# A change to a kernel

A Trainium2 kernel in Tile. Each change is traced through the code before it is run; then its result is given, and at the end why.

## The inputs

From the reference program:

~~~python
D_MODEL = 1024
BATCH = 1
SEQ = 1024
DEPTH = 1
MIX_WIDTH = D_MODEL
RWKV_WIDTH = MIX_WIDTH // 2
RWKV_HEAD = 64
RWKV_HEADS = RWKV_WIDTH // RWKV_HEAD
DECAY_LORA = 64
ICLR_LORA = 64
VMIX_LORA = 32
MLA_WIDTH = MIX_WIDTH - RWKV_WIDTH
MLA_V_HEAD = 64
MLA_HEADS = MLA_WIDTH // MLA_V_HEAD
MLA_NOPE = 64
MLA_ROPE = 32
Q_LORA = 384
KV_LORA = 256
ROPE_THETA = 10000.0
Q_BLOCK = 128
NORM_EPS = 1e-6
GN_EPS = 64e-5
SHIFT_WIDTH = 3 * RWKV_WIDTH + DECAY_LORA + ICLR_LORA
O_GR = SHIFT_WIDTH
O_CQ = O_GR + RWKV_WIDTH
O_CKV = O_CQ + Q_LORA
O_KR = O_CKV + KV_LORA
O_GM = O_KR + MLA_ROPE
IN_WIDTH = O_GM + MLA_WIDTH
kernel_name = 'hymba_rwkv7_mla_adaln_block'
_first_inputs = setup_inputs
~~~

The reference program's inputs, by name, type and shape:

~~~text
x: float32 [1, 1024, 1024]
c: float32 [1, 1024]
positions: int32 [1, 1024]
norm_g: float32 [1, 1024]
w_ada: float32 [1, 1024, 3072]
b_ada: float32 [1, 3072]
w_in: float32 [1, 1024, 3360]
w_vmix_down: float32 [0, 1024, 32]
mu_shift: float32 [1, 1664]
mu_vmix: float32 [0, 32]
w0: float32 [1, 512]
w_decay_up: float32 [1, 64, 512]
a0: float32 [1, 512]
w_iclr_up: float32 [1, 64, 512]
v0: float32 [0, 512]
w_vmix_up: float32 [0, 32, 512]
k_k: float32 [1, 512]
k_a: float32 [1, 512]
r_k: float32 [1, 8, 64]
lnx_w: float32 [1, 512]
lnx_b: float32 [1, 512]
q_norm_g: float32 [1, 384]
kv_norm_g: float32 [1, 256]
w_uq: float32 [1, 384, 768]
w_ukv: float32 [1, 256, 1024]
w_out: float32 [1, 1024, 1024]
final_g: float32 [1024]
~~~

## The kernel

This version passes the check below. Parts that the changes do not touch are left out, as marked.

~~~python
import math
from contextlib import ExitStack, contextmanager
import numpy as np
import concourse.bass as bass
import concourse.tile as tile
from concourse import mybir
from concourse._compat import with_exitstack
F32 = mybir.dt.float32
F32R = mybir.dt.float32r
BF16 = mybir.dt.bfloat16
I32 = mybir.dt.int32
AF = mybir.ActivationFunctionType
ALU = mybir.AluOpType
AX = mybir.AxisListType
PSUM = bass.MemoryType.PSUM
DRAM = bass.MemoryType.DRAM
P = 128
S = 1024
D = 1024
NK = D // P
HALF = 512
H = 8
NP = 4
RW = 512
C = 64
NC_ = S // C
O_LORA = 1536
O_GR = 1664
O_CQ = 2176
O_CKV = 2560
O_KR = 2816
O_GM = 2848
EPS = 1e-6
GN_EPS = 64e-5
KAPPA = math.exp(-0.5)
PRIO = 3000
QUICK = 30
BKR = 6
BV = 4
CB = {"GA": 10, "rq": 3, "KB": 2, "ST": 2, "N": 1}
AHEAD = 3
WRAW = 2
PREP = (0, 1, 2, 3, 4, 5, 7)
PROD = (8, 9, 13, 14)
TURN = (2, 3, 4, 5)
TMAT = (11, 13)
STEPS = (16, 16, 24, 24, 24, 24, 24, 24, 24, 24, 9)
RATE = (2.3, 2.3, 2, 2, 2, 2, 2, 2, 1.7, 0.7, 1)
SCALE = 96 ** -0.5
_COLS = [("c", 8), ("norm_g", 8), ("b_shift", 8), ("b_scale", 8), ("mu", 13), ("a0", 4), ("k_k", 4),
         ("k_a", 4), ("r_k", 4), ("lnx_w", 8), ("lnx_b", 8), ("q_g", 3), ("kv_g", 2),
         ("inv", 1), ("sgn", 1), ("hs_a", 1), ("hs_b", 1), ("ones", 1), ("pw", 1)]
_COL = {}
for _n, _k in _COLS:
    _COL[_n] = sum(k for _, k in _COLS[: len(_COL)])
NCOL = sum(k for _, k in _COLS)
_CST = [("ident", 128), ("blk", 128), ("cum", 128), ("m_a", 128), ("m_b", 128), ("caus", 128)]
_CS = {}
for _n, _k in _CST:
    _CS[_n] = (sum(k for _, k in _CST[: len(_CS)]), _k)
NCST = sum(k for _, k in _CST)
@with_exitstack
def hymba_kernel(ctx: ExitStack, tc: tile.TileContext, x, pos, cols, cst, winit, w_ada, b_gate, w_in, w_lora, w0,
                 w_uqn, w_uqr, w_k, w_v, w_out, final_g, out, dbg=None):
    nc = tc.nc
    V, A, G, T, SY = nc.vector, nc.scalar, nc.gpsimd, nc.tensor, nc.sync
    def tap(name, ap):
        if dbg is not None and name in dbg:
            SY.dma_start(dbg[name], ap)
    def pool(stack, name, bufs=1, **kw):
        if kw.get("space") is not DRAM:
            kw["reuse_waits"] = "tile"
        return stack.enter_context(tc.tile_pool(name=name, bufs=bufs, **kw))
    const = pool(ctx, "const")
    dram = pool(ctx, "dram", space=DRAM)
    colt = const.tile([P, NCOL], F32, name="colt")
    SY.dma_start(colt[:], cols)
    cstt = const.tile([P, NCST], F32, name="cstt")
    SY.dma_start(cstt[:], cst)
    def col(name, i=0):
        return colt[:, _COL[name] + i: _COL[name] + i + 1]
    def cs(name):
        a, n = _CS[name]
        return cstt[:, a: a + n]
    ident = cs("ident")
    identb = const.tile([P, P], BF16, name="identb")
    V.tensor_copy(identb[:], ident)
    causb = const.tile([P, P], BF16, name="causb")
    V.tensor_copy(causb[:], cs("caus"))
    rs = [const.tile([P, 8], F32, name=f"rs{i}") for i in range(2)]
    d_cos = dram.tile([P, S], F32, name="d_cos")
    d_sin = dram.tile([P, S], F32, name="d_sin")
    d_gate = dram.tile([1, D], F32, name="d_gate")
    d_bv = [dram.tile([P, S], F32, name=f"d_bv{p}") for p in range(NP)]
    d_y = [dram.tile([P, S], F32, name=f"d_y{p}") for p in range(NP)]
    d_gr = [dram.tile([P, S], F32, name=f"d_gr{p}") for p in range(NP)]
    d_gm = [dram.tile([P, S], F32, name=f"d_gm{p}") for p in range(NP)]
    d_c = [dram.tile([P, S], F32, name=f"d_c{p}") for p in range(5)]
    d_kr = dram.tile([2, 32, S], F32, name="d_kr")
    d_n = [dram.tile([32, 32, 32], F32, name=f"d_n{i}") for i in range(8)]
    d_w = [dram.tile([32, 32, 32], F32, name=f"d_w{i}") for i in range(8)]
    d_qr = dram.tile([2, H, 32, S], F32, name="d_qr")
    held = ExitStack()
# ... lines 104 to 107 left out
    hTh = [hpool.tile([P, S], F32R, name=f"hTh{k}") for k in range(NK)]
    hTl = [hpool.tile([P, S], F32R, name=f"hTl{k}") for k in range(NK)]
    w_in_r = w_in.rearrange("(k p) n -> p k n", p=P)
    def load_w(c0, m, dst=wpool, nb=4):
        parts = []
        for q in range(2):
            ks = slice(q * 4, q * 4 + 4)
            raw = wpool.tile([P, 4, P], F32, tag="wraw", name="wraw", bufs=WRAW)
            hi = dst.tile([P, 4, P], F32R, tag="whi", name="whi", bufs=nb - 1)
            lo = dst.tile([P, 4, P], F32R, tag="wlo", name="wlo", bufs=nb - 1)
            SY.dma_start(raw[:, :, :m], w_in_r[:, ks, c0:c0 + m])
            A.copy(hi[:, :, :m], raw[:, :, :m])
            G.tensor_tensor(lo[:, :, :m], raw[:, :, :m], hi[:, :, :m].bitcast(F32), ALU.subtract)
            parts.append((hi, lo))
        return parts
    def mm3(ps, m, w, hsl, k, first, last):
        hi, lo = w[k // 4]
        a, b = hTh[k][:, hsl], hTl[k][:, hsl]
        T.matmul(ps[:m], lhsT=hi[:, k % 4, :m], rhs=a, start=first, stop=False)
        T.matmul(ps[:m], lhsT=hi[:, k % 4, :m], rhs=b, start=False, stop=False)
        T.matmul(ps[:m], lhsT=lo[:, k % 4, :m], rhs=a, start=False, stop=last)
    evp = pool(ctx, "evp")
    banks = ExitStack()
    psM = pool(banks, "psM", 2, space=PSUM)
    banks_a = ExitStack()
    psA = pool(banks_a, "psA", 2, space=PSUM)
    left = ExitStack()
    lwp = pool(left, "lwp")
    LW = lwp.tile([P, S], F32, name="LW")
    hpi = lwp.tile([P, 1], F32, name="hpi")
    V.memset(hpi[:], math.pi / 2)
    a0h = lwp.tile([P, 4], F32, name="a0h")
    V.tensor_scalar(a0h[:], colt[:, _COL["a0"]:_COL["a0"] + 4], 0.5, None, ALU.mult)
    kah = lwp.tile([P, 4], F32, name="kah")
    V.tensor_scalar(kah[:], colt[:, _COL["k_a"]:_COL["k_a"] + 4], 0.5, None, ALU.mult)
    kam = lwp.tile([P, 4], F32, name="kam")
    V.tensor_scalar(kam[:], kah[:], -1.0, 1.0, ALU.mult, ALU.add)
    omu = lwp.tile([P, 13], F32, name="omu")
# ... lines 146 to 148 left out
    def etile(nm):
        return evp.tile([P, HALF], F32, tag="e2", name=nm, bufs=3)
    def evac_shift(ti, dest):
        carry = []
        def f(h, ps):
            if dest is None:
                o = etile("pst")
            else:
                o = rkvp.tile([P, HALF], F32, tag="v" if dest[1] == "v" else "kr", name=f"rkv_{dest}_{h}",
                              bufs=BV if dest[1] == "v" else BKR)
                rkv[dest + (h,)] = o
            A.activation(o[:], ps[:], AF.Copy, scale=omu[:, ti:ti + 1])
            V.scalar_tensor_tensor(o[:, 1:], ps[:, 0:HALF - 1], col("mu", ti), o[:, 1:], ALU.mult, ALU.add)
            if h == 0:
                cy = evp.tile([P, 1], F32, tag="cy", name="cy", bufs=4)
                V.tensor_scalar(cy[:], ps[:, HALF - 1:HALF], col("mu", ti), None, ALU.mult)
                carry.append(cy)
            else:
                V.tensor_tensor(o[:, 0:1], o[:, 0:1], carry[0][:], ALU.add)
            if dest is None:
                hs = slice(h * HALF, (h + 1) * HALF)
                A.activation(LW[0:64, hs], o[0:64], AF.Tanh)
                A.copy(LW[64:128, hs], o[64:128])
        return f
    def evac_gate(dst):
        def f(h, ps):
            tg = etile("tg")
            A.activation(tg[:], ps[:], AF.Tanh, scale=0.5)
            V.scalar_tensor_tensor(tg[:], tg[:], 1.0, ps[:], ALU.add, ALU.mult)
            SY.dma_start(dst[:, h * HALF:(h + 1) * HALF], tg[:])
        return f
    cc = colt[:, _COL["c"]:_COL["c"] + 8]
    csil = const.tile([P, 8], F32, name="csil")
    A.activation(csil[:], cc, AF.Tanh, scale=0.5)
    V.scalar_tensor_tensor(csil[:], csil[:], 1.0, cc, ALU.add, ALU.mult)
    V.tensor_scalar(csil[:], csil[:], 0.5, None, ALU.mult)
    w_ada_r = w_ada.rearrange("(e p) n -> p e n", p=P)
    GROUP = [(O_LORA, evac_shift(12, None)), (RW, evac_shift(4, (0, "k"))), (0, evac_shift(0, (0, "r")))]
    with ExitStack() as s0:
        st = pool(s0, "st0")
        xt = [ch.tile([P, D], F32, tag=t, name=f"xt{i}", bufs=CB[t])
              for i, t in enumerate(("rq", "rq", "rq", "KB", "KB", "ST", "ST", "N"))]
        bs1 = st.tile([P, 8], F32, name="bs1")
        V.tensor_scalar(bs1[:], colt[:, _COL["b_scale"]:_COL["b_scale"] + 8], 1.0, None, ALU.add)
        def load_ada(kt):
            parts = []
            for q in range(4):
                t = ch.tile([P, 2, 2, P], F32, tag="GA", name="wa", bufs=CB["GA"])
                for g in range(2):
                    SY.dma_start(t[:, :, g, :], w_ada_r[:, 2 * q:2 * q + 2, g * D + kt * P:g * D + (kt + 1) * P])
                parts += [t[:, 0], t[:, 1]]
            return parts
        for i in range(8):
            SY.dma_start(xt[i][:], x[i * P:(i + 1) * P, :])
        wa = [load_ada(0)]
        ws = [load_w(c0, P, *a) for (c0, _), a in zip(GROUP, ((), (), (st, 3)))]
        for i in range(8):
            junk = st.tile([P, D], F32, tag="junk", name="junk")
            ss = st.tile([P, 1], F32, tag="ss", name="ss", bufs=8)
            A.activation(junk[:], xt[i][:], AF.Square, accum_out=ss[:])
            V.tensor_scalar(ss[:], ss[:], 1.0 / D, EPS, ALU.mult, ALU.add)
            G.tensor_tensor(ss[:], ss[:], col("pw"), ALU.pow)
            V.tensor_scalar(xt[i][:], xt[i][:], ss[:], None, ALU.mult)
        acc = [[(psM if m == 0 else psA).tile([P, HALF], F32, tag=t, name=f"acc{m}{h}", bufs=1 if m == 1 else 2)
                for h, t in enumerate(tags)] for m, tags in enumerate((("mm", "mm"), ("rc", "ry"), ("rt", "rt")))]
        for kt in range(NK):
            w = wa[kt]
            if kt + 1 < NK:
                wa.append(load_ada(kt + 1))
            ma = st.tile([P, 2, P], F32, tag="ma", name="ma", bufs=2)
            V.tensor_scalar(ma[:], w[0], csil[:, 0:1], None, ALU.mult)
            for e in range(1, 8):
                V.scalar_tensor_tensor(ma[:], w[e], csil[:, e:e + 1], ma[:], ALU.mult, ALU.add)
            mp = psA.tile([P, 2], F32, tag="rp", name="mp")
            T.matmul(mp[:, 0:1], lhsT=ma[:, 0, :], rhs=col("ones"), start=True, stop=True)
            T.matmul(mp[:, 1:2], lhsT=ma[:, 1, :], rhs=col("ones"), start=True, stop=True)
            sc = st.tile([P, 2], F32, tag="sc", name="sc", bufs=2)
            V.tensor_scalar(sc[:, 0:1], mp[:, 0:1], col("b_shift", kt), None, ALU.add)
            V.tensor_scalar(sc[:, 1:2], mp[:, 1:2], bs1[:, kt:kt + 1], col("norm_g", kt), ALU.add, ALU.mult)
            for h in range(2):
                hs = slice(h * HALF, (h + 1) * HALF)
                tp = psA.tile([P, HALF], F32, tag="rp", name="tp")
                for j in range(4):
                    T.transpose(tp[:, j * P:(j + 1) * P], xt[h * 4 + j][:, kt * P:(kt + 1) * P], ident)
                hf = st.tile([P, HALF], F32, tag="hf", name="hf", bufs=2)
                A.activation(hf[:], tp[:], AF.Identity, scale=sc[:, 1:2], bias=sc[:, 0:1])
                A.copy(hTh[kt][:, hs], hf[:])
                V.tensor_tensor(hTl[kt][:, hs], hf[:], hTh[kt][:, hs].bitcast(F32), ALU.subtract)
                for m in range(3):
                    mm3(acc[m][h], P, ws[m], hs, kt, kt == 0, kt == NK - 1)
        for m in range(3):
            for h in range(2):
                GROUP[m][1](h, acc[m][h])
    for k in range(NK):
        tap(f"hT{k}", hTh[k][:].bitcast(F32))
    tap("LW", LW[:])
    def proj(c0, m, evac):
        def steps(w):
            for h in range(2):
                ps = psM.tile([P, HALF], F32, tag="mm", name="mm")
                for k in range(NK):
                    mm3(ps, m, w, slice(h * HALF, (h + 1) * HALF), k, k == 0, k == NK - 1)
                    if k == NK - 1:
                        evac(h, ps)
                    yield
        return lambda: load_w(c0, m), steps
    def shift_tile(p, nm):
        ti = {"r": 0, "k": 4, "v": 8}[nm] + p
        return proj(ti * P, P, evac_shift(ti, (p, nm)))
    def latent(which, c0, n, base):
        def ev(i):
            def f(h, ps):
                cr = etile("craw")
                A.copy(cr[:], ps[:])
                SY.dma_start(d_c[base + i][:, h * HALF:(h + 1) * HALF], cr[:])
                sq = etile("csq")
                A.activation(sq[:], ps[:], AF.Square)
                sp = psM.tile([P, 4], F32, tag="mm", name="lps")
                for j in range(4):
                    T.matmul(sp[:, j:j + 1], lhsT=sq[:, j * P:(j + 1) * P], rhs=col("ones"), start=True, stop=True)
                r = rs[which][:, h * 4:h * 4 + 4]
                if i == 0:
                    V.tensor_copy(r, sp[:])
                else:
                    V.tensor_tensor(r, r, sp[:], ALU.add)
                if i == n - 1:
                    V.tensor_scalar(r, r, 1.0 / (n * P), EPS, ALU.mult, ALU.add)
                    G.tensor_tensor(r, r, col("pw").to_broadcast([P, 4]), ALU.pow)
            return f
        return [proj(c0 + i * P, P, ev(i)) for i in range(n)]
    def tables():
        lim = 3.1415925
        for h in range(2):
            hs = slice(h * HALF, (h + 1) * HALF)
            pi_ = etile("pi_")
            SY.dma_start(pi_[:].bitcast(I32), pos[:, hs].to_broadcast([P, HALF]))
# ... lines 285 to 288 left out
            V.tensor_scalar(nn[:], ang[:], 1.0 / (2 * math.pi), 12582912.0, ALU.mult, ALU.add)
            V.tensor_scalar(nn[:], nn[:], 12582912.0, None, ALU.subtract)
            for part in (6.25, 0.033203125, 2 * math.pi - 6.25 - 0.033203125):
                V.scalar_tensor_tensor(ang[:], nn[:], -part, ang[:], ALU.mult, ALU.add)
            V.tensor_scalar(ang[:], ang[:], lim, -lim, ALU.min, ALU.max)
            V.scalar_tensor_tensor(nn[:], ang[:], -1.0, ang[:], ALU.mult, ALU.max)
            A.activation(nn[:], nn[:], AF.Sin, scale=-1.0, bias=hpi[:])
            A.activation(ang[:], ang[:], AF.Sin, scale=col("sgn"))
            SY.dma_start(d_cos[:, hs], nn[:])
            SY.dma_start(d_sin[:, hs], ang[:])
    def rotate(x, n, hs, dst, tile=None, tabs=None):
        swap = [(i + 16) % 32 for i in range(32)]
        tile = tile or (lambda nm, dt=F32: evp.tile([P, HALF], dt, tag="e2", name=nm, bufs=3))
        x = x[0:n]
        y = tile("rot")[0:n]
        V.stream_shuffle(y, x, swap)
        for i, (t, d) in enumerate(((x, d_cos), (y, d_sin))):
            if tabs is None:
                tab = tile("tab")[0:n]
                SY.dma_start(tab, d[0:n, hs])
            else:
                tab = tabs[i][:, hs]
            V.tensor_tensor(t, t, tab, ALU.mult)
        V.tensor_tensor(x, x, y, ALU.add)
        hi = tile("rh", F32R)[0:n]
        lo = tile("rl", F32R)[0:n]
        A.copy(hi, x)
        V.tensor_tensor(lo, x, hi.bitcast(F32), ALU.subtract)
        SY.dma_start(dst[0], hi.bitcast(F32))
        SY.dma_start(dst[1], lo.bitcast(F32))
    def krope():
        def ev(h, ps):
            hs = slice(h * HALF, (h + 1) * HALF)
            kr = etile("kraw")
            A.copy(kr[0:32], ps[0:32])
            rotate(kr, 32, hs, [d_kr[j, :, hs] for j in range(2)])
        return proj(O_KR, 32, ev)
    tm = pool(left, "tm")
    TTs = [ch.tile([P, 8, C], F32, name=f"TT{i}") for i in range(2)]
# ... lines 328 to 330 left out
    def t2(nm, shape=(P, 8, C)):
        return tm.tile(list(shape), F32, tag="t2", name=nm, bufs=5)
    def flat(t):
        return t[:].rearrange("p c t -> p (c t)")
    def prep(un):
        p, h = un["p"], un["h"]
        hs = slice(h * HALF, (h + 1) * HALF)
        cp = slice(p * P, (p + 1) * P)
        r, k = (rkv.pop((p, n, h)) for n in "rk")
        wl = tm.tile([P, P], F32, tag="wl", name="wl", bufs=2)
        SY.dma_start(wl[:], w_lora[:, cp])
        w0b = tm.tile([P, P], F32, tag="w0b", name="w0b", bufs=2)
        SY.dma_start(w0b[:], w0[:, cp].to_broadcast([P, P]))
        sq = t2("sq", (P, HALF))
        A.activation(sq[:], k[:], AF.Square, scale=col("k_k", p))
        yield
        ps = psA.tile([P, 4, P], F32, tag="rp", name="zps")
# ... lines 348 to 351 left out
        V.tensor_tensor(z[:], ps[:], w0b[:, None, :].to_broadcast([P, 4, P]), ALU.add)
        A.activation(z[:], z[:], AF.Tanh, scale=0.5)
        V.tensor_scalar(z[:], z[:], 0.5, 0.5, ALU.mult, ALU.add)
        ps = psA.tile([P, HALF], F32, tag="rp", name="nps")
        for i in range(4):
            T.matmul(ps[:, 2 * i:2 * i + 2], lhsT=sq[:, i * P:(i + 1) * P], rhs=cs("blk")[:, ::64],
                     start=True, stop=True)
        rn = tm.tile([P, 8], F32, tag="rn", name="rn", bufs=2)
# ... lines 360 to 362 left out
        ps = psA.tile([P, HALF], F32, tag="rp", name="aps")
        T.matmul(ps[:], lhsT=wl[64:128], rhs=LW[64:128, hs], start=True, stop=True)
        ta = t2("ta")
        A.activation(flat(ta), ps[:], AF.Tanh, scale=0.5, bias=a0h[:, p:p + 1])
        A.copy(sq[:].rearrange("p (a c) -> p a c", c=C), rn[:, :, None].to_broadcast([P, 8, C]))
        kw = t2("kw")
        V.tensor_scalar(kw[:], ta[:], kah[:, p:p + 1], kam[:, p:p + 1], ALU.mult, ALU.add)
        V.tensor_tensor(flat(kw), flat(kw), k[:], ALU.mult)
        yield
        ps = psA.tile([P, 8, C], F32, tag="rp", name="cps")
        for i in range(4):
            T.matmul(flat(ps)[:, i * P:(i + 1) * P], lhsT=z[:, i, :], rhs=cs("cum"), start=True, stop=True)
        E = tm.tile([P, 8, C + 1], F32, tag="E", name="E")
        G.memset(E[:, :, 0:1], 1.0)
        A.activation(E[:, :, 1:], ps[:], AF.Exp, scale=-KAPPA)
        Ei = t2("Ei")
        A.activation(Ei[:], ps[:], AF.Exp, scale=KAPPA)
        eL = ch.tile([P, 8], F32, tag="eL", name="eL", bufs=4)
        G.tensor_copy(eL[:], E[:, :, C])
        yield
        ps = psA.tile([P, HALF], F32, tag="rp", name="kps")
        for i in range(4):
            T.transpose(ps[:, i * P:(i + 1) * P], sq[:, i * P:(i + 1) * P], ident)
        kn = t2("kn")
        V.scalar_tensor_tensor(flat(kn), k[:], col("k_k", p), ps[:], ALU.mult, ALU.mult)
        kb = tm.tile([P, 8, 2, C], F32, tag="kb", name="kb", bufs=2)
        rq = ch.tile([P, 8, 2, C], F32, tag="rq", name="rq", bufs=CB["rq"])
        G.tensor_tensor(rq[:, :, 1, :], r[:].rearrange("p (c t) -> p c t", t=C), E[:, :, 1:], ALU.mult)
        for s in range(2):
            rows = slice(s * 64, s * 64 + 64)
            G.tensor_tensor(kb[rows, :, 1 - s, :], kw[rows], Ei[rows], ALU.mult)
        V.scalar_tensor_tensor(flat(kw), r[:], col("r_k", p), flat(kw), ALU.mult, ALU.mult)
# ... lines 395 to 400 left out
        ps = psA.tile([P, HALF], F32, tag="rp", name="bps")
        T.matmul(ps[:], lhsT=cs("blk"), rhs=flat(kw), start=True, stop=True)
        v = rkv.pop((p, "v", h))
        bv = t2("bv0", (P, HALF))
        V.tensor_tensor(bv[:], ps[:], v[:], ALU.mult)
# ... lines 406 to 408 left out
    def products(un, q, s):
        p, h, kb, rq = un["p"], un["h"], un["kb"], un["rq"]
        ps = psA.tile([P, 4, P], F32, tag="rp", name="gps")
# ... lines 412 to 417 left out
        ga = ch.tile([P, 4, P], F32, tag="GA", name="GA", bufs=CB["GA"])
# ... lines 419 to 424 left out
    def alloc_b(un):
        un["KB"] = ch.tile([P, 2, 8, C], F32, tag="KB", name="KB", bufs=CB["KB"])
        un["ST"] = ch.tile([P, 8, 2, C], F32, tag="ST", name="ST", bufs=CB["ST"])
    def turn_kb(un, s):
        ps = psA.tile([P, 8, C], F32, tag="rt", name="tps")
        rows = slice(s * 64, s * 64 + 64)
        for c in range(8):
            T.transpose(ps[:, c, :], un["kb"][rows, c, :, :].rearrange("p a t -> p (a t)"), ident[rows, rows])
        A.activation(un["KB"][:, s], ps[:], AF.Copy, scale=col("hs_b" if s else "hs_a"))
    def turn_v(un, q):
        qs = slice(q * 4, q * 4 + 4)
        ps = psA.tile([64, 4, P], F32, tag="rt", name="vps")
        for i in range(4):
            c = q * 4 + i
            T.transpose(ps[:, i, :], un["v"][:, c * C:(c + 1) * C], ident)
        A.copy(un["ST"][64:128, qs, 0, :], ps[:, :, 0:64])
        A.copy(un["ST"][0:64, qs, 1, :], ps[:, :, 64:128])
    def invert(un):
        i = 2 * un["p"] + un["h"]
        N = ch.tile([P, 32, 32], F32, tag="N", name="N", bufs=CB["N"])
        for q in range(4):
            SY.dma_start(N[q * 32:(q + 1) * 32], d_n[i][:])
        W = ch.tile([P, 8, 32], F32, tag="W", name="W")
        SY.dma_start(W[:].rearrange("p i t -> p (i t)"), winit)
        tp = ch.tile([P, 128], F32, tag="wtmp", name="wtmp")
# ... lines 450 to 458 left out
    def fetch(un):
        i = 2 * un["p"] + un["h"]
        TT = un["TT"] = TTs[un["h"]]
        dw = d_w[i][:].rearrange("(s c b) i j -> s b i c j", s=2, b=2)
        W1 = ch.tile([P, 8, 32], F32, tag="W1", name="W1")
        T1 = un["T1"] = ch.tile([P, 8, 32], F32, tag="T1", name="T1")
        for s in range(2):
            a = s * 64
            SY.dma_start(W1[a:a + 32], dw[s, 0])
            SY.dma_start(TT[a + 32:a + 64, :, 32:64], dw[s, 1])
            SY.dma_start(TT[a:a + 32, :, 0:32], dw[s, 0])
            V.transpose(flat(T1)[a:a + 32], flat(W1)[a:a + 32])
    def tmat(un):
        GA, TT, T1 = un["GA"], un["TT"], un["T1"]
        ps = psA.tile([P, 8, 32], F32, tag="rt", name="y1ps")
# ... lines 474 to 478 left out
        Y1 = ch.tile([P, 8, 32], F32, tag="Y1", name="Y1")
# ... lines 480 to 482 left out
        ps = psA.tile([P, 8, 32], F32, tag="rt", name="y2ps")
# ... lines 484 to 495 left out
    def quick():
        with tc.high_priority(offset=QUICK):
            yield
    def chain(un, nxt):
# ... lines 500 to 506 left out
        rcs = psA.tile([P, 2, 3, C], F32, tag="rc", name="rc", bufs=1)
        Y = un["Y"] = psA.tile([P, 8, C], F32, tag="ry", name="Y", bufs=1)
        for c in range(8):
# ... lines 510 to 513 left out
            UV = ch.tile([P, 2, C], F32, tag="UV", name="UV", bufs=3)
            X = ch.tile([P, C], F32, tag="X", name="X", bufs=2)
            last = c == 7 and nxt is None
            with quick():
# ... lines 518 to 520 left out
                if not last:
                    Sd = ch.tile([P, C], F32, tag="Sd", name="Sd", bufs=2)
# ... lines 523 to 545 left out
    def post(un):
        p, h, Y = un["p"], un["h"], un["Y"]
        hs = slice(h * HALF, (h + 1) * HALF)
        ys = evp.tile([P, 8, C], F32, tag="p2", name="ys", bufs=2)
        A.copy(ys[:], Y[:])
        s1 = evp.tile([P, 8], F32, tag="s1", name="s1")
# ... lines 552 to 555 left out
        y2 = evp.tile([P, 8, C], F32, tag="p2", name="y2", bufs=2)
        A.activation(y2[:], ys[:], AF.Square)
        s2 = evp.tile([P, 8], F32, tag="s2", name="s2")
# ... lines 559 to 562 left out
        for _ in range(3):
            yield
        for q in range(2):
            last = p == NP - 1 and h == 1
            ps = (psM if last else psA).tile([64, 4, P], F32, tag="mm" if last else "rt", name="ytps")
# ... lines 568 to 574 left out
        bv = evp.tile([P, HALF], F32, tag="p2", name="bv", bufs=2)
# ... lines 576 to 578 left out
        gr = evp.tile([P, HALF], F32, tag="p2", name="gr", bufs=2)
# ... lines 580 to 583 left out
    def gate_r(p):
        return proj(O_GR + p * P, P, evac_gate(d_gr[p]))
    def gate_m(p):
        return proj(O_GM + p * P, P, evac_gate(d_gm[p]))
    st2 = ExitStack()
    lat = {}
    def split_to(hi, lo, src, hi_eng="act", lo_eng="dve"):
        if hi_eng == "act":
            A.copy(hi, src)
        else:
            G.tensor_scalar(hi, src, 1.0, 1.0, ALU.mult, ALU.mult)
        (V if lo_eng == "dve" else G).tensor_tensor(lo, src, hi.bitcast(F32), ALU.subtract)
    def load_c(which, n, base, nm):
        chi = [cpool.tile([P, S], F32R, name=f"{nm}h{i}") for i in range(n)]
        clo = [cpool.tile([P, S], F32R, name=f"{nm}l{i}") for i in range(n)]
        for h in range(2):
            hs = slice(h * HALF, (h + 1) * HALF)
            if which:
                ps = psM.tile([P, HALF], F32, tag="mm", name="rps")
# ... lines 603 to 614 left out
    def load_up(w, g, n, c0, m, tag, raws, his, bufs=1):
        hi = his.tile([P, n, m], F32R, tag=tag + "h", name=tag + "h", bufs=bufs)
        lo = his.tile([P, n, m], F32R, tag=tag + "l", name=tag + "l", bufs=bufs)
        for k in range(n):
            raw = raws(tag + "r")[:, :m]
            SY.dma_start(raw, w[k * P:(k + 1) * P, c0:c0 + m])
            G.tensor_scalar(raw, raw, col(g, k), 1.0, ALU.mult, ALU.mult)
            split_to(hi[:, k], lo[:, k], raw)
        return hi, lo
    def up(ps, n, w, c0, m, ct, hs):
        hi, lo = w
        chi, clo = ct
        for k in range(n):
            T.matmul(ps, lhsT=hi[:, k, c0:c0 + m], rhs=chi[k][:, hs], start=k == 0, stop=False)
            T.matmul(ps, lhsT=hi[:, k, c0:c0 + m], rhs=clo[k][:, hs], start=False, stop=False)
            T.matmul(ps, lhsT=lo[:, k, c0:c0 + m], rhs=chi[k][:, hs], start=False, stop=k == n - 1)
            if k < n - 1:
                yield
    def load_qk(hp, raws=etile):
        return (load_up(w_k, "kv_g", 2, hp * P, P, "wk", raws, b1), load_up(w_uqn, "q_g", 3, hp * P, P, "wq", raws, b1))
    def heads_qk(hp, w):
        wk, wq = w
        for n, w, ct, dst in ((2, wk, lat["ckv"], KT), (3, wq, lat["cq"], QT)):
            for h in range(2):
                hs = slice(h * HALF, (h + 1) * HALF)
                ps = psM.tile([P, HALF], F32, tag="mm", name="qkps")
                yield from up(ps[:], n, w, 0, P, ct, hs)
                for s in range(2):
                    rows = slice(s * 64, s * 64 + 64)
                    t = dst[hp % 2]
                    A.copy(t[0:64, s, 0, hs], ps[rows])
                    V.tensor_tensor(t[0:64, s, 1, hs], ps[rows], t[0:64, s, 0, hs].bitcast(F32), ALU.subtract)
                yield
        for s in range(2):
            G.dma_start(QT[hp % 2][64:96, s], d_qr[:, 2 * hp + s].rearrange("j r t -> r j t"))
    KT, QT = [], []
    def qk_tiles(pool, b):
        KT.append(pool.tile([96, 2, 2, S], F32R, name=f"kt{b}"))
        QT.append(pool.tile([96, 2, 2, S], F32R, name=f"qt{b}"))
        for s in range(2):
            G.dma_start(KT[b][64:96, s], d_kr[:].rearrange("j r t -> r j t"))
    def latents():
        nonlocal cpool, b1
        left.close()
        cpool = pool(st2, "cT")
        b1 = pool(st2, "b1")
        lat["cq"] = load_c(0, 3, 0, "cq")
        yield
        lat["ckv"] = load_c(1, 2, 3, "ckv")
        yield
        lat["wr"] = [load_up(w_uqr, "q_g", 3, 0, P, "wq", etile, b1)]
        yield
    def values():
        nonlocal Vt
        right.close()
        Vt = pool(st2, "vt").tile([P, 8, NP, 2, 2, C], F32R, name="Vt")
        ckv = lat["ckv"]
        with ExitStack() as s2:
            b2 = pool(s2, "b2v")
            def raws(nm):
                return b2.tile([P, HALF], F32, tag="raw", name=nm, bufs=4)
            def qrope(i, h):
                hs = slice(h * HALF, (h + 1) * HALF)
                ps = psM.tile([P, HALF], F32, tag="mm", name="qrps")
                yield from up(ps[:], 3, lat["wr"][i], 0, P, lat["cq"], hs)
                q1 = b2.tile([P, HALF], F32, tag="q1", name="q1", bufs=2)
                A.copy(q1[:], ps[:])
                rotate(q1, P, hs, [d_qr[j, 4 * i:4 * i + 4, :, hs].rearrange("h r t -> (h r) t") for j in range(2)],
                       lambda nm, dt=F32: b2.tile([P, HALF], dt, tag=nm, name=nm, bufs=2), tabs)
                yield
            tabs = []
            lat["wr"].append(load_up(w_uqr, "q_g", 3, P, P, "wr", raws, b2))
            wv = load_up(w_v, "kv_g", 2, 0, 512, "wv", raws, b2)
            for d in (d_cos, d_sin):
                tabs.append(b2.tile([P, S], F32, name="tabs", tag="tabs", bufs=2))
                SY.dma_start(tabs[-1][:], d[:])
            yield from qrope(0, 0)
            for i in range(8):
                ps = psM.tile([P, HALF], F32, tag="mm", name="vps")
                ts_ = slice(i * P, (i + 1) * P)
                for k in range(2):
                    T.matmul(ps[:], lhsT=ckv[0][k][:, ts_], rhs=wv[0][:, k, :], start=k == 0, stop=False)
# ... lines 697 to 701 left out
                for s in range(2):
                    A.copy(Vt[:, i, :, s, s, :], pv[:, :, s, :])
                for s in range(2):
                    V.tensor_tensor(Vt[:, i, :, s, 1 - s, :], pv[:, :, s, :], Vt[:, i, :, s, s, :].bitcast(F32),
                                    ALU.subtract)
                yield
                if i in (0, 2, 4):
# ... lines 709 to 714 left out
    def gate_row():
        for q in range(4):
            qs = slice(q * 256, (q + 1) * 256)
            ag = wpool.tile([P, 256], F32, tag="ag", name="ag")
            for e in range(8):
                wg = wpool.tile([P, 256], F32, tag="wg", name="wg", bufs=2)
# ... lines 721 to 723 left out
                if e == 0:
                    V.tensor_scalar(ag[:], wg[:], csil[:, 0:1], None, ALU.mult)
                else:
                    V.scalar_tensor_tensor(ag[:], wg[:], csil[:, e:e + 1], ag[:], ALU.mult, ALU.add)
            gs = wpool.tile([1, 256], F32, tag="gs", name="gs")
            SY.dma_start(gs[:], b_gate[:, qs])
            gp = psM.tile([1, 256], F32, tag="mm", name="gp")
# ... lines 731 to 735 left out
    tiles = [shift_tile(0, "v"), shift_tile(1, "k"), shift_tile(1, "r"), shift_tile(1, "v")]
# ... lines 737 to 739 left out
    def filler():
        ws = [tiles[0][0]()]
        gr = gate_row()
        for i, (_, steps) in enumerate(tiles):
            if i + 1 < len(tiles):
                ws.append(tiles[i + 1][0]())
            if i == 9:
                tables()
            if i >= 4:
                next(gr, None)
            if i == len(tiles) - 1:
                while not turned:
                    yield
                la = latents()
                for j, _ in enumerate(steps(ws[i])):
                    if j % 3 == 0:
                        next(la, None)
                    yield
            else:
                yield from steps(ws[i])
        yield from values()
    def after(n):
        at_ = {}
        def put(j, f):
            at_.setdefault(j, []).append(f)
        if n < 8:
            g = prep(units[n])
            for j in PREP:
                put(j, lambda g=g: next(g, None))
            for j, (q, s) in zip(PROD, ((0, 0), (0, 1), (1, 0), (1, 1))):
                put(j, lambda q=q, s=s: products(units[n], q, s))
            put(PROD[3], lambda: invert(units[n]))
        if 1 <= n < 9:
            un = units[n - 1]
            put(0, lambda: alloc_b(un))
            put(1, lambda: fetch(un))
            for j, (f, a) in zip(TURN, ((turn_kb, 0), (turn_kb, 1), (turn_v, 0), (turn_v, 1))):
                put(j, lambda f=f, a=a: f(un, a))
            g2 = tmat(un)
# ... lines 779 to 788 left out
    for n in range(11):
        at_ = after(n)
        rec = chain(units[n - 2], units[n - 1] if n % 2 == 0 else None) if 2 <= n < 10 else None
        for j in range(STEPS[n]):
            if rec is not None:
                next(rec, None)
            for f in at_.pop(j, ()):
                f()
            if n == 8 and j == TURN[3]:
                turned.append(1)
            debt += RATE[n]
            while debt >= 1:
                next(fill, None)
                debt -= 1
        assert not at_, at_.keys()
    for _ in fill:
        pass
    held.close()
    banks_a.close()
    for p in range(NP):
        tap(f"y{p}", d_y[p][:])
        tap(f"gm{p}", d_gm[p][:])
    for p in range(5):
        tap(f"c{p}", d_c[p][:])
    tap("cos", d_cos[:])
    tap("sin", d_sin[:])
    yp_pool = pool(ctx, "yp", side="right")
    yg = [yp_pool.tile([P, S], F32, name=f"yg{p}") for p in range(NP)]
    st3 = ExitStack()
    qk_tiles(pool(st3, "qk1", side="right"), 1)
    at = pool(st3, "at", 2, side="right")
    psB = pool(banks, "psB", space=PSUM)
    rss = b1.tile([P, 8], F32, name="rss")
    V.tensor_scalar(rss[:], rs[0][:], SCALE, None, ALU.mult)
    rsn = b1.tile([P, 8], F32, name="rsn")
    V.tensor_scalar(rsn[:], rs[0][:], -SCALE, None, ALU.mult)
    PTs = {}
    def scores(hp, s, i):
        qh, ql = (QT[hp % 2][:, s, j] for j in range(2))
        kh, kl = (KT[hp % 2][:, s, j] for j in range(2))
        n = (i + 1) * P
        qs = slice(i * P, (i + 1) * P)
        sp = psB.tile([P, S], F32, tag="s", name="sp", bufs=2)
        for a in range(0, n, HALF):
# ... lines 833 to 835 left out
            T.matmul(sp[:, a:e], lhsT=qh[:, qs], rhs=kl[:, a:e], start=False, stop=False)
            T.matmul(sp[:, a:e], lhsT=ql[:, qs], rhs=kh[:, a:e], start=False, stop=not lastp)
            if lastp:
                T.matmul(sp[:, n - P:n], lhsT=identb[:], rhs=causb[:], start=False, stop=True)
        mx = at.tile([P, 1], F32, tag="mx", name="mx", bufs=4)
        V.reduce_max(mx[:], sp[:, 0:n], axis=AX.X)
        V.tensor_scalar(mx[:], mx[:], rsn[:, i:i + 1], None, ALU.mult)
        pr = at.tile([P, S], F32, tag="pr", name="pr", bufs=3)
        sm = at.tile([P, 1], F32, tag="sm", name="sm", bufs=4)
        A.activation(pr[:, 0:n], sp[:, 0:n], AF.Exp, scale=rss[:, i:i + 1], bias=mx[:], accum_out=sm[:])
        V.reciprocal(sm[:], sm[:])
        G.tensor_scalar(pr[:, 0:n], pr[:, 0:n], sm[:], 1.0, ALU.mult, ALU.mult)
        return pr
    def turn(hp, s, i, pr):
        g, b = i // 2, i % 2
        if b == 0:
            PTs[hp, s, g] = [[at.tile([P, 4, 256], F32R, tag=f"PT{w}", name=f"PT{w}", bufs=3) for w in "hl"]
                             for _ in range(0, i + 2, 4)]
        bs = slice(b * P, (b + 1) * P)
        for j0 in range(0, i + 1, 4):
            m = min(4, i + 1 - j0)
            th, tl = PTs[hp, s, g][j0 // 4]
            tp = psB.tile([P, 4, P], F32, tag="tp", name="tp", bufs=2)
            for j in range(m):
                T.transpose(tp[:, j, :], pr[:, (j0 + j) * P:(j0 + j + 1) * P], ident)
            A.copy(th[:, 0:m, bs], tp[:, 0:m])
            V.tensor_tensor(tl[:, 0:m, bs], tp[:, 0:m], th[:, 0:m, bs].bitcast(F32), ALU.subtract)
    def mix(hp, s, g):
        nj = 2 * g + 2
        yp = yg[hp]
        PT = PTs.pop((hp, s, g))
        op = psM.tile([P, 256], F32, tag="mm", name="op")
        for j in range(nj):
            a = P if j == nj - 1 else 0
            th, tl = PT[j // 4]
            lw = Vt[:, j, hp, s, :, :].rearrange("p a d -> p (a d)")
            T.matmul(op[:, a:256], lhsT=lw, rhs=th[:, j % 4, a:256], start=j == 0, stop=False)
            T.matmul(op[:, a:256], lhsT=lw, rhs=tl[:, j % 4, a:256], start=False, stop=j == nj - 1)
        gs = slice(g * 256, (g + 1) * 256)
        main = slice(s * 64, s * 64 + 64)
        rest = slice(64 - s * 64, 128 - s * 64)
        oc = evp.tile([P, 256], F32, tag="p2", name="oc", bufs=2)
        A.copy(oc[main], op[rest])
        V.tensor_tensor(oc[main], op[main], oc[main], ALU.add)
        G.tensor_tensor(yp[main, gs], oc[main], yp[main, gs], ALU.mult)
    def attend(hp):
        SY.dma_start(yg[hp][:], d_gm[hp][:])
        for s in range(2):
            for i in range(8):
                queue.append((hp, s, i, scores(hp, s, i)))
                if len(queue) > AHEAD:
                    drain()
    def drain():
        hp, s, i, pr = queue.pop(0)
        turn(hp, s, i, pr)
        if i % 2:
            mix(hp, s, i // 2)
    queue = []
    for hp in range(NP):
        if hp + 1 < NP:
            for _ in heads_qk(hp + 1, load_qk(hp + 1)):
                pass
        with tc.high_priority(offset=PRIO):
            attend(hp)
    with tc.high_priority(offset=PRIO):
        while queue:
            drain()
    st3.close()
    st2.close()
    banks.close()
    for p in range(NP):
        tap(f"yg{p}", yg[p][:])
    o1 = pool(ctx, "o1")
    psC = pool(ctx, "psC", 8, space=PSUM)
    gb = o1.tile([P, D], F32, name="gb")
    SY.dma_start(gb[:], d_gate[:].to_broadcast([P, D]))
    fg = o1.tile([P, D], F32, name="fg")
    SY.dma_start(fg[:], final_g.to_broadcast([P, D]))
    yh = [o1.tile([P, S], F32R, name=f"yh{k}") for k in range(8)]
    yl = [o1.tile([P, S], F32R, name=f"yl{k}") for k in range(8)]
    wo = {}
    for n in range(2):
        for k in range(8):
            if n == 0:
                if k < 4:
                    yr = o1.tile([P, S], F32, tag="yr", name="yr", bufs=2)
                    SY.dma_start(yr[:], d_y[k][:])
                else:
                    yr = yg[k - 4]
                for h in range(2):
                    hs = slice(h * HALF, (h + 1) * HALF)
                    split_to(yh[k][:, hs], yl[k][:, hs], yr[:, hs])
            raw = o1.tile([P, HALF], F32, tag="wor", name="wor", bufs=2)
            SY.dma_start(raw[:], w_out[k * P:(k + 1) * P, n * HALF:(n + 1) * HALF])
            G.tensor_tensor(raw[:], raw[:], gb[:, n * HALF:(n + 1) * HALF], ALU.mult)
            hi = o1.tile([P, HALF], F32R, tag="woh", name="woh", bufs=10)
            lo = o1.tile([P, HALF], F32R, tag="wol", name="wol", bufs=10)
            split_to(hi[:], lo[:], raw[:])
            wo[n, k] = (hi, lo)
    def omm(ps, n, k, i, first, last):
        ts_ = slice(i * P, (i + 1) * P)
        hi, lo = wo[n, k]
        T.matmul(ps, lhsT=yh[k][:, ts_], rhs=hi[:], start=first, stop=False)
        T.matmul(ps, lhsT=yh[k][:, ts_], rhs=lo[:], start=False, stop=False)
        T.matmul(ps, lhsT=yl[k][:, ts_], rhs=hi[:], start=False, stop=last)
    pso = [psC.tile([P, HALF], F32, tag="po", name="po") for _ in range(8)]
# ... lines 942 to 945 left out
    for i in range(8):
        xr = o1.tile([P, D], F32, tag="xr", name="xr", bufs=8)
        SY.dma_start(xr[:], x[i * P:(i + 1) * P, :])
        xo.append(xr)
        V.tensor_tensor(xr[:, 0:HALF], xr[:, 0:HALF], pso[i][:], ALU.add)
    for i in range(8):
        ps = psC.tile([P, HALF], F32, tag="po", name="po")
# ... lines 953 to 956 left out
        jk = o1.tile([P, D], F32, tag="jk", name="jk", bufs=1)
        ss = o1.tile([P, 1], F32, tag="oss", name="oss", bufs=2)
        A.activation(jk[:], xr[:], AF.Square, accum_out=ss[:])
        V.tensor_scalar(ss[:], ss[:], 1.0 / D, EPS, ALU.mult, ALU.add)
        G.tensor_tensor(ss[:], ss[:], col("pw"), ALU.pow)
        V.scalar_tensor_tensor(xr[:], xr[:], ss[:], fg[:], ALU.mult, ALU.mult)
        SY.dma_start(out[i * P:(i + 1) * P, :], xr[:])
def _layout(inputs):
    f = {k: np.asarray(v) for k, v in inputs.items()}
    def c(v):
        return np.ascontiguousarray(v)
    def colpack(v):
        return v.reshape(-1, P).T
    def two(v):
        return np.repeat(v.reshape(H, 1, 64), 2, axis=1).reshape(-1)
# ... lines 972 to 979 left out
    parts["inv"] = np.tile(inv.astype(np.float32), 8)
    parts["sgn"] = np.tile(np.repeat(np.array([-1.0, 1.0], np.float32), 16), 4)
# ... lines 982 to 984 left out
    parts["pw"] = np.full(P, -0.5, np.float32)
    cols = c(np.concatenate([colpack(parts[n]) for n, _ in _COLS], axis=1).astype(np.float32, copy=False))
    i = np.arange(P)
    same = (i[:, None] // 64) == (i[None, :] // 64)
    m, s, t = (i // 64)[:, None], (i % 64)[:, None], (i % 64)[None, :]
    tri = np.where((i // 64)[None, :] == 0, s < t, s <= t)
    one = np.float32(1)
    cst = {
        "ident": np.eye(P), "blk": same, "cum": same & (i[:, None] <= i[None, :]),
        "m_a": tri * np.where(m == 0, 0.5, 1.0), "m_b": tri * np.where(m == 0, 1.0, 0.5),
        "caus": np.where(i[None, :] > i[:, None], -1e30, 0.0),
    }
    w = np.zeros((4, 32, 8, 32), np.float32)
    for q in range(4):
        w[q, :, np.arange(8), 4 * np.arange(8) + q] = one
    cst = c(np.concatenate([cst[n].astype(np.float32) for n, _ in _CST], axis=1))
    uq = f["w_uq"][0].reshape(384, H, 96)
    ukv = f["w_ukv"][0].reshape(256, H, 128)
    return {
        "x": c(f["x"][0]), "pos": c(f["positions"].reshape(1, S)), "cols": cols, "cst": cst,
        "winit": w.reshape(P, 256),
        "w_ada": c(f["w_ada"][0]), "b_gate": c(ada[2 * D:].reshape(1, D)), "w_in": c(f["w_in"][0]),
# ... lines 1007 to 1011 left out
def kernel(**inputs):
    import concourse.bacc as _bacc
    from concourse.bass_utils import run_bass_kernel_spmd as _run
    arrays = _layout(inputs)
    nc = _bacc.Bacc("TRN2", target_bir_lowering=False, num_devices=1)
    args = [nc.dram_tensor(f"in_{n}", a.shape, mybir.dt.from_np(a.dtype), kind="ExternalInput").ap()
            for n, a in arrays.items()]
    out = nc.dram_tensor("out_0", (S, D), F32, kind="ExternalOutput").ap()
    with tile.TileContext(nc) as tc:
        hymba_kernel(tc, *args, out)
    r = _run(nc, [{f"in_{n}": a for n, a in arrays.items()}], core_ids=[0])
    return r.results[0]["out_0"].reshape(1, S, D)
~~~

## The check

Each version is built for the chip and then run in the instruction-level simulator with its race detector on. The run must end, and the outputs must be finite and agree with the reference within bounds. A version can fail by a data race, a semaphore race, a deadlock, NaN or inf, wrong values, a read of memory that it has not written, or a refusal by the build. The simulator fills memory that was never written with NaN and refuses most reads of bytes that still belong to an earlier tile. Tile gives a tile its slot at its first write; tiles of one tag take their slots in the order in which the code first writes them, while other ready work may be reordered; a deadlock over slots is found when the kernel is built. The race detector takes semaphore waits and drains, with what follows from them, as order. Queue order serves between TensorE's matmuls and transposes, except in the row-tile case below; on another engine it does not order a compute instruction's write after an earlier compute instruction's read, whatever the distance. It also counts as data races, when nothing orders them, two engines on one PSUM bank and 32-partition quadrant, reads included; two matmuls from different row tiles of one tiling mode into one bank and quadrant; and two Pool instructions in which different Q7 cores both read or both write the same 16 partitions, the cores being counted from each operand's start partition. A wait on an engine's compute instruction covers its earlier compute instructions. Most reads of SBUF or PSUM bytes last written under another tensor's name are refused, padding included.

## Change 1, to the kernel above

~~~diff
--- before.py
+++ after.py
@@ -813,7 +813,7 @@
     tap("cos", d_cos[:])
     tap("sin", d_sin[:])
     yp_pool = pool(ctx, "yp", side="right")
-    yg = [yp_pool.tile([P, S], F32, name=f"yg{p}") for p in range(NP)]
+    yg = [yp_pool.tile([P, S], F32, name=f"yg{p}", tag="yg", bufs=2) for p in range(NP)]
     st3 = ExitStack()
     qk_tiles(pool(st3, "qk1", side="right"), 1)
     at = pool(st3, "at", 2, side="right")
@@ -840,7 +840,7 @@
         mx = at.tile([P, 1], F32, tag="mx", name="mx", bufs=4)
         V.reduce_max(mx[:], sp[:, 0:n], axis=AX.X)
         V.tensor_scalar(mx[:], mx[:], rsn[:, i:i + 1], None, ALU.mult)
-        pr = at.tile([P, S], F32, tag="pr", name="pr", bufs=3)
+        pr = at.tile([P, S], F32, tag="pr", name="pr", bufs=5)
         sm = at.tile([P, 1], F32, tag="sm", name="sm", bufs=4)
         A.activation(pr[:, 0:n], sp[:, 0:n], AF.Exp, scale=rss[:, i:i + 1], bias=mx[:], accum_out=sm[:])
         V.reciprocal(sm[:], sm[:])
~~~

### Trace

1. Hunk 1: the four `yg{p}` tiles, [P, S] F32 and 4096 bytes per partition each, formerly four names with one slot each, now share tag `yg` with `bufs=2` in `yp_pool` (right side). Hunk 2: tag `pr` in pool `at` goes from `bufs=3` to `bufs=5`, again 4096 bytes per slot. No PSUM, index or engine operand changes.

2. Space. `yp_pool` goes from 16384 to 8192 bytes. `at` grows by 2 x 4096 = 8192 bytes. Both pools are on the right side and live together, so the sum is unchanged while `at` is open, and it falls by 8192 once `st3` closes. No new space refusal appears.

3. Does the `pr` change disturb the queue? With `AHEAD = 3`, `attend` appends and drains when the length exceeds 3, so up to four `pr` tiles sit in `queue` in trace order. With five slots, the fifth `scores` gets a slot without any release; the sixth needs the first tile's release, which follows `turn` of the first tile, already traced. The transposes in `turn` are its last readers. Nothing circular, and nothing reads `pr[:, n:]`.

4. Lifetimes of `yg`. First write: `SY.dma_start(yg[hp][:], d_gm[hp][:])` in `attend(hp)`. Updates: `G.tensor_tensor(yp[main, gs], oc[main], yp[main, gs], ALU.mult)` in `mix`. Last reads: in the output phase, `yr = yg[k - 4]` and then `split_to(yh[k][:, hs], yl[k][:, hs], yr[:, hs])`, for k = 4..7 and h = 0, 1. That phase is traced after all four heads pairs.

5. Slots by hand. `attend(0)` gives slot 0 to `yg[0]`; `attend(1)` gives slot 1 to `yg[1]`. `attend(2)` writes `yg[2]` and needs one of these two slots; that of `yg[0]` is freed only when every accessor of `yg[0]` is done, including the `A.copy` and `V.tensor_tensor` of `split_to` at k = 4. That of `yg[1]` is freed only when its accessors are done too, meaning k = 5.

6. Can the scheduler hoist the k = 4 split ahead of `attend(2)`? Its input `yg[0]` is complete after the mixes of hp = 0. Its outputs are `yh[4]` and `yl[4]` in pool `o1`, opened after `st3.close()`, `st2.close()` and `banks.close()`. So the question is whether those bytes can be free while hp = 2 is stuck.

7. Sizes. `o1` holds `gb` and `fg` (8 KiB), `yh` and `yl` (64 KiB), `yr` 8, `wor` 4, `woh` 20, `wol` 20, `xr` 32 and `jk` 4 KiB: 160 KiB plus `oss`. `Vt` is 8*4*2*2*64*4 = 65536 bytes. About 208 KiB are usable on trn2, so `o1` and the live `Vt` together already exceed the space: 160 + 64 = 224 KiB. `o1` must lie on bytes of the closed pools.

8. Which tiles under `yl[4]`? `o1` and the `st2` pools are both on the default side. Starting where `cT` started, with tiles placed in code order, `yl[4]` would lie at about 8 + 32 + 16 = 56 KiB. `cT` takes 5 x 2 x 4 = 40 KiB and `b1` about 5 KiB (`wk` 2 KiB, `wq` 3 KiB), so `Vt` covers roughly 45 to 109 KiB, and `yl[4]` falls on `Vt`. `yh[4]`, near 24 KiB, falls on `cT`, whose last readers in `heads_qk(3)` do not need `yg[2]`; that half might be free. The V subtract into `yl[4]` would not be. Exact placement is the allocator's, hence an estimate.

9. Can `Vt` be released without `yg[2]`? Its last reader is the matmul in `mix(3, 1, 3)`. In hp = 2, each `mix` fills an `oc` from tag `p2`, `bufs=2`, last read by the Pool multiply on `yg[2]`. Two mixes fill both slots; the third `A.copy(oc[main], op[rest])` gets none. Its `op` then stays in `psM` tag `mm`, also two slots, so the following mixes stop as well. `Vt` is never released.

10. The cycle closes: `yg[2]` write, release of `yg[0]`, split at k = 4 into `yl[4]`, release of `Vt`, mixes of hp = 2, `yg[2]` write. `tc.high_priority` changes choice among ready work only and cannot open it. The per-tile `reuse_waits` helps `yh[4]`, not `yl[4]`.

11. Weighing. The slot wait also prevents an overwrite of `yg[0]`, so stale or wrong values do not come first, and no unordered access arises. The `pr` deepening is harmless. The expected first failure is a slot deadlock found at build; the remaining doubt is the unseen placement of `o1`.

Verdict before the run: it deadlocks (chance of passing: 4 in 100).

### Result

The version deadlocked.

~~~text
DeadlockException: Deadlock detected!
Tile yg2_6985 (needed by I-8208, InstDMACopy from kernel.py::882) is waiting for a slot of tag 'yg' of pool 'yp' (bufs=2); all of that tag's slots are held by yg0_6983, yg1_6984.
Tile oc_8507 (needed by I-8508, InstTensorCopy from kernel.py::878) is waiting for a slot of tag 'p2' of pool 'evp' (bufs=2); all of that tag's slots are held by oc_8374, oc_8434.
Tile op_8629 (needed by I-8630, InstMatmult from kernel.py::872) is waiting for a slot of tag 'mm' of pool 'psM' (bufs=2); all of that tag's slots are held by op_8494, op_8568.
Tile PTh_8716 (needed by I-8727, InstTensorCopy from kernel.py::861) is waiting for a slot of tag 'PTh' (without tag= or offset=, a tile's tag is its name) of pool 'at' (bufs=3); all of that tag's slots are held by PTh_8602, PTh_8654, PTh_8714.
Tile tp_8789 (needed by I-8790, InstMatmult from kernel.py::860) is waiting for a slot of tag 'tp' (without tag= or offset=, a tile's tag is its name) of pool 'psB' (bufs=2); all of that tag's slots are held by tp_8725, tp_8750.
Tile pr_8858 (needed by I-8860, InstActivation from kernel.py::845) is waiting for a slot of tag 'pr' (without tag= or offset=, a tile's tag is its name) of pool 'at' (bufs=5); all of that tag's slots are held by pr_8673, pr_8709, pr_8738, pr_8780, pr_8810.
Tile sp_8899 (needed by I-8900, InstMatmult from kernel.py::835) is waiting for a slot of tag 's' of pool 'psB' (bufs=2); all of that tag's slots are held by sp_8850, sp_8869.
If the tiles on a line above must be live at the same time, raise bufs= for their tag or give some of them another tag.
  line 1020, in kernel: with tile.TileContext(nc) as tc:
~~~

## Trying a fix

Step 10 found it: `yg2_6985`, needed by I-8208 at line 882, waits while `yg0_6983` and `yg1_6984` hold both `yg` slots until the output phase. Step 9 covers `oc_8507` and `op_8629`. Each head pair's result must leave SBUF before its slot is reused.

~~~diff
--- before.py
+++ after.py
@@ -891,4 +891,6 @@
         if i % 2:
             mix(hp, s, i // 2)
+            if s == 1 and i == 7:
+                SY.dma_start(d_gm[hp][:], yg[hp][:])
     queue = []
     for hp in range(NP):
@@ -905,5 +907,5 @@
     banks.close()
     for p in range(NP):
-        tap(f"yg{p}", yg[p][:])
+        tap(f"yg{p}", d_gm[p][:])
     o1 = pool(ctx, "o1")
     psC = pool(ctx, "psC", 8, space=PSUM)
@@ -918,9 +920,6 @@
         for k in range(8):
             if n == 0:
-                if k < 4:
-                    yr = o1.tile([P, S], F32, tag="yr", name="yr", bufs=2)
-                    SY.dma_start(yr[:], d_y[k][:])
-                else:
-                    yr = yg[k - 4]
+                yr = o1.tile([P, S], F32, tag="yr", name="yr", bufs=2)
+                SY.dma_start(yr[:], (d_y[k] if k < 4 else d_gm[k - 4])[:])
                 for h in range(2):
                     hs = slice(h * HALF, (h + 1) * HALF)
~~~

The store after the last mix becomes the last use of each `yg` tile. The store of pair 0 is traced during `attend(1)`, before `attend(2)` asks for its slot, so two slots suffice. The F32 round trip through `d_gm` changes no value, and no pool grows. The extra `yr` loads reuse two slots in code order. The remaining risk is a left-out reader of `yg` or a second scheduling fault behind the deadlock; both look small. Chance of passing: 91 in 100.

The patched version passed the check.

The run confirms that two `yg` slots with five `pr` slots build and pass once finished pairs go through `d_gm`; the patched version was not run on a chip. The patch cures the fault and keeps both changed counts. It gives up SBUF residence: every pair is stored and reloaded, though pairs 2 and 3 lose no slot and need neither. The `tap` hunk is not exercised with `dbg=None`, so it is not proven.

## Why change 1 failed

The deciding rule is Tile's: a slot is freed only after its tile's last accessor, and the last accessors of `yg[0]` and `yg[1]` were the reads in `split_to`, traced after every mix. Before the change each tile had its own name and its own slot, so a reader in the output phase held up no write. That the early split was blocked by space is likely; no message names an `o1` tile.

On a chip. The build stops while the instructions are being ordered, so no program exists and nothing reaches a chip.

The trace in hindsight. The forecast before the first run was right. Steps 4, 5 and 9 decided it and hold.

Step 7 is false: "8*4*2*2*64*4 = 65536 bytes" is 32768, so its "160 + 64 = 224 KiB" is 160 + 32 = 192 KiB, below 208. To show the overlap by size alone takes more residents: `yg` 8, `evp` tags `e2` and `p2` 10 and `cstt` 3 KiB give 213 KiB.

Step 8 is false in "roughly 45 to 109 KiB": by its own start that is 45 to 77, which still contains 56. Its placement was an estimate and leaned on left-out allocations; the deadlock does not show that `yl[4]` lies on `Vt`. The harmless `pr` growth of step 3 stands: the patched version keeps five slots and passes.

To carry over. When distinctly named tiles are put under one tag with fewer slots, find each tile's last accessor, read or write, through later phases, and check that it can run before the write that needs its slot, including whether its destination lies in a pool opened only after others close.
